# A change to a kernel

A Trainium2 kernel in Tile for eight cores. Each change is traced through the code before it is run; then its result is given, and at the end why.

## The inputs

From the reference program:

~~~python
D_MODEL = 2048
BATCH = 1
SEQ = 512
DEPTH = 1
D_MIX = D_MODEL
NSA_HEADS = 16
NSA_KV_GROUPS = 4
NSA_REP = NSA_HEADS // NSA_KV_GROUPS
HEAD_DIM = 64
NSA_WIDTH = NSA_HEADS * HEAD_DIM
GMLP_WIDTH = D_MIX - NSA_WIDTH
GMLP_GROUPS = 8
GMLP_GROUP_DIM = GMLP_WIDTH // GMLP_GROUPS
GMLP_CHUNK = 128
CMP_BLOCK = 32
CMP_STRIDE = 16
CMP_HIDDEN = 256
SEL_BLOCK = 64
SEL_TOPK = 16
WINDOW = 512
Q_BLOCK = 128
N_BRANCH = 3
Q_COLS = NSA_WIDTH
KV_COLS = NSA_KV_GROUPS * HEAD_DIM
GATE_COLS = NSA_HEADS * N_BRANCH
IN_COLS = Q_COLS + 6 * KV_COLS + GATE_COLS + 2 * GMLP_WIDTH
D_FF = 5632
CONV_WIDTH = 3
NORM_EPS = 1e-6
LN_EPS = 1e-5
NEG_BIG = -1e30
SEL_BIG = 1e9
kernel_name = "hybrid_nsa_gmlp_convffn"
_drawn_inputs = setup_float32
def setup_float32(seed: int = 0) -> dict:
    key = jax.random.key(0)
    ks = jax.random.split(key, 18)
    f32 = jnp.float32
    nrm = lambda k, shape, s: jax.random.normal(k, shape, f32) * s
    return {
        "x": nrm(ks[0], (BATCH, SEQ, D_MODEL), 1.0),
        "attn_norm_w": 1.0 + nrm(ks[1], (D_MODEL,), 0.02),
        "w_in": nrm(ks[2], (D_MODEL, IN_COLS), D_MODEL ** -0.5),
        "q_norm_w": 1.0 + nrm(ks[3], (HEAD_DIM,), 0.02),
        "k_norm_w": 1.0 + nrm(ks[4], (N_BRANCH, HEAD_DIM), 0.02),
        "cmp_pos": nrm(ks[5], (2, CMP_BLOCK, HEAD_DIM), 0.1),
        "cmp_w1": nrm(ks[6], (2, CMP_BLOCK * HEAD_DIM, CMP_HIDDEN), (CMP_BLOCK * HEAD_DIM) ** -0.5),
        "cmp_w2": nrm(ks[7], (2, CMP_HIDDEN, HEAD_DIM), CMP_HIDDEN ** -0.5),
        "gmlp_ln_w": 1.0 + nrm(ks[8], (GMLP_WIDTH,), 0.02),
        "gmlp_ln_b": nrm(ks[9], (GMLP_WIDTH,), 0.02),
        "spatial_w": nrm(ks[10], (GMLP_GROUPS, GMLP_CHUNK, GMLP_CHUNK), 0.5 * GMLP_CHUNK ** -0.5),
        "spatial_b": 1.0 + nrm(ks[11], (GMLP_GROUPS, GMLP_CHUNK), 0.1),
        "w_out": nrm(ks[12], (D_MIX, D_MODEL), D_MIX ** -0.5),
        "ffn_norm_w": 1.0 + nrm(ks[13], (D_MODEL,), 0.02),
        "w_up": nrm(ks[14], (D_MODEL, 2 * D_FF), D_MODEL ** -0.5),
        "conv_w": nrm(ks[15], (CONV_WIDTH, 2 * D_FF), CONV_WIDTH ** -0.5),
        "conv_b": nrm(ks[16], (2 * D_FF,), 0.02),
        "w_down": nrm(ks[17], (D_FF, D_MODEL), D_FF ** -0.5),
    }
def setup_float32(seed=0):
    import zlib
    import numpy as np
    out = dict(_drawn_inputs(seed))
    spreads = {}
    factors = {'attn_norm_w': 4.316,
     'q_norm_w': 8.0,
     'k_norm_w': 8.0,
     'gmlp_ln_w': 8.0,
     'gmlp_ln_b': 8.0,
     'ffn_norm_w': 4.065,
     'conv_b': 4.262}
    for name, (base, spread) in spreads.items():
        noise = np.random.default_rng([zlib.crc32(name.encode()), seed]).standard_normal(out[name].shape)
        drawn = base * np.exp(spread * noise) if base else spread * noise
        out[name] = jnp.asarray(drawn.astype(out[name].dtype))
    for name, factor in factors.items():
        out[name] = (out[name] * factor).astype(out[name].dtype)
    return out
def setup_inputs():
    return {k: jnp.asarray(v).astype(jnp.bfloat16) for k, v in setup_float32(0).items()}
~~~

## The kernel

This version passes the check below. Parts that the changes do not touch are left out, as marked.

~~~python
import numpy as np
import concourse.bass as bass
from concourse import mybir
AF = mybir.ActivationFunctionType
ALU = mybir.AluOpType
AX = mybir.AxisListType
BF = mybir.dt.bfloat16
F16 = mybir.dt.float16
F32 = mybir.dt.float32
EIGHT = ("core_a", "core_b", "hbm")
NEG = -1e30
C_G = (2.0 / np.pi) ** 0.5
def input_shard_spec():
    return {
        "w_out": (None, EIGHT),
        "w_down": (None, EIGHT),
        "spatial_w": (EIGHT, None, None),
        "spatial_b": (EIGHT, None),
        "gmlp_ln_w": (EIGHT,),
        "gmlp_ln_b": (EIGHT,),
        "ffn_norm_w": (EIGHT,),
    }
# ... lines 23 to 45 left out
def kernel(tc, ins, outs):
    nc = tc.nc
    V, S, G, PE, SP = nc.vector, nc.scalar, nc.gpsimd, nc.tensor, nc.sync
# ... lines 49 to 54 left out
    ):
        def T(pool, shape, dt, name, **kw):
            return pool.tile(shape, dt, name=name, **kw)
        def PA(shape, dt=F32, tag="A"):
            ctr[0] += 1
            tot = 512 if dt == F32 else 1024
            t = ps.tile([128, tot], dt, name=f"ps{ctr[0]}", tag=tag)
            v = t[:, : int(np.prod(shape[1:]))]
            if len(shape) == 3:
                v = v.rearrange("p (a b) -> p a b", a=shape[1])
            if len(shape) == 4:
                v = v.rearrange("p (a b c) -> p a b c", a=shape[1], b=shape[2])
            return v
        def W(shape, dt, name, bufs=2, pool=None):
            ctr[0] += 1
            return (pool or wk).tile(shape, dt, name=f"{name}_{ctr[0]}", tag=name, bufs=bufs)
# ... lines 71 to 92 left out
        def bcast(dst, src, pat):
            s = next(sem)
            inc = cc.remote_dma_broadcast_einops(dst, src, remote_sem=s, repeat=pat)
            return lambda: cc.wait_inc(s, inc, acquire=[dst])
        ET = mybir.EngineType
# ... lines 98 to 102 left out
        id16 = T(per, [128, 128], F16, "id16")
        id32 = T(per, [128, 128], F32, "id32")
        ones32 = T(per, [128, 128], F32, "ones32")
        onesb = T(per, [128, 2], BF, "onesb")
        vr1 = T(per, [8, 128], BF, "vr1")
        vrB = T(per, [24, 128], BF, "vrB")
        vr2 = T(per, [128, 128], BF, "vr2")
        vc1 = T(per, [128, 8], F32, "vc1")
        vcB = T(per, [128, 24], F32, "vcB")
        vc2 = T(per, [128, 64], F32, "vc2")
        identb, mask_t = cb[:, 0:128], cb[:, 128:256]
        trim, tcm, mct = cb[:, 256:768], cb[:, 768:896], cb[:, 896:1408]
        x = ins["x"]
        win = ins["w_in"].rearrange("(k p) n -> p k n", p=128)
        pid = SP.partition_id()
        grp = pid // 2
        c_par, c_i16, c_i32, c_kr, c_qr = _consts()
        d_par = nc.inline_tensor(c_par.reshape(4, 128))
        d_i16 = nc.inline_tensor(c_i16)
        d_i32 = nc.inline_tensor(c_i32)
        d_kr = nc.inline_tensor(c_kr)
        d_qr = nc.inline_tensor(c_qr)
# ... lines 125 to 128 left out
        QA = T(wk, [128, 2, 512], F16, "QA")
        QB = T(wk, [128, 2, 512], F16, "QB")
        KS = T(wk, [128, 512], F16, "KS")
        KW = T(wk, [128, 512], F16, "KW")
        KC = T(wk, [128, 128], F16, "KC")
# ... lines 134 to 140 left out
        wi = T(early, [128, 16, 582], BF, "wi")
        w1 = T(early, [128, 16, 256], BF, "w1")
        xTs = [
            x1g[i][:].rearrange("p r t c -> p (r t c)").bitcast(F16).rearrange("p (t k) -> p t k", k=8) for i in range(2)
        ]
        xo = T(early, [128, 1024], BF, "xo")
        xoT = [T(early, [128, 64, 8], F16, f"xoT{i}") for i in range(2)]
        pair = T(early, [128, 128], F32, "pair")
        wz = T(early, [128, 256], BF, "wz")
        def ld(dst, src):
            SP.dma_start(out=dst, in_=src)
        def wi_load(lo, off, n):
            ld(wi[:, :, lo : lo + n], win[:, :, bass.ds(off, n)])
        half_neg = T(per, [128, 8], F32, "half_neg")
        V.memset(wz[:], 0.0)
        V.memset(half_neg[:], -0.5)
        ld(xo[0:64, :], x[0, bass.ds(pid * 64, 64), 0:1024])
        S.dma_start(out=xo[64:128, :], in_=x[0, bass.ds(spid * 64, 64), 1024:2048])
        G.dma_start(out=id16[:], in_=d_i16[:, :])
        V.memset(cb[:, 128:], 0.0)
        anwb = T(early, [128, 1024], BF, "anwb")
        for i in range(2):
            G.dma_start(
                out=anwb[64 * i : 64 * i + 64, :],
                in_=ins["attn_norm_w"][1024 * i : 1024 * i + 1024].partition_broadcast(64),
            )
        G.affine_select(
            mask_t, mask_t, pattern=[[1, 128]], base=0, channel_multiplier=-1, compare_op=ALU.is_ge, fill=NEG
        )
        G.affine_select(
            trim[:, 384:512], trim[:, 384:512], pattern=[[-1, 128]], base=0, channel_multiplier=1,
            compare_op=ALU.is_ge, fill=NEG,
        )
        t3 = tcm.rearrange("p (b n) -> p b n", n=32)
        G.affine_select(
            t3, t3, pattern=[[128, 4], [-16, 32]], base=-31, channel_multiplier=1, compare_op=ALU.is_ge, fill=NEG
        )
        G.affine_select(mct, mct, pattern=[[1, 512]], base=-31, channel_multiplier=-16, compare_op=ALU.is_ge, fill=NEG)
        wact = T(per, [128, 1], BF, "wact")
        S.activation(wact[:], wz[:, 0:1], AF.Gelu_apprx_tanh)
        V.memset(QA[64:128], 0.0)
        V.memset(QB[0:64], 0.0)
        V.memset(KC[0:64, :], 0.0)
        V.memset(ones32[:], 1.0)
        V.memset(onesb[:], 1.0)
        ld(vr1[2:4, :], d_par[bass.ds(par * 2, 2), :])
        ld(vr1[4:6, :], ins["ffn_norm_w"].rearrange("(r c) -> r c", c=128))
        wi_load(0, grp * 64 + par * 256 + 1536, 64)
        wi_load(64, grp * 64 + par * 256 + 2048, 64)
        wi_load(128, grp * 64 + par * 256 + 1024, 64)
        def gate(ap):
            ld(scr[0:1, ntok[0] : ntok[0] + 1], ap if ap.dtype == BF else ap.bitcast(BF)[:, 0:1])
            ntok[0] += 1
        scr = T(per, [128, 64], BF, "scr")
        ntok = [0]
        last = []
        def bulk(dst, src, lim=2):
            if len(last) >= lim:
                prev = last.pop(0)
                ld(scr[0:1, ntok[0] : ntok[0] + 1], prev)
                ntok[0] += 1
            ld(dst, src)
            d2 = dst[0:1]
            while len(d2.shape) > 2:
                d2 = d2[:, 0]
            last.append(d2[:, 0:1])
        def loads2():
            wi_load(192, pid * 128, 128)
            wi_load(320, pid * 6 + 2560, 6)
            ld(KS[64:128, :], d_kr[:, 0:512])
            ld(KW[0:64, :], d_kr[:, 512:1024])
            ld(QA[67:69], d_qr[bass.ds(pid * 2, 2), :].rearrange("s (a c) -> s a c", a=2))
            ld(QB[3:5], d_qr[bass.ds(pid * 2, 2), :].rearrange("s (a c) -> s a c", a=2))
            for k in range(0, 16, 8):
                ld(wi[:, k : k + 8, 326:454], win[:, k : k + 8, bass.ds(pid * 128 + 3632, 128)])
        def loads_w1(k):
            ld(w1[:, k : k + 8], ins["cmp_w1"].rearrange("i (c p) n -> p i c n", p=128)[:, bass.ds(par, 1), k : k + 8])
        def loads2b():
            ld(w2[:], ins["cmp_w2"].rearrange("i (c p) n -> p i c n", p=128)[:, bass.ds(par, 1)])
            ld(KC[64:128, :], d_kr[:, 1024:1152])
            ld(spw[:], ins["spatial_w"][0])
            ld(lnb_bc[:], ins["gmlp_ln_b"][:].partition_broadcast(128))
            ld(sb_bc[:], ins["spatial_b"].rearrange("o d -> (o d)").partition_broadcast(128))
        def loads2c():
            for k in range(0, 16, 8):
                bulk(wi[:, k : k + 8, 454:582], win[:, k : k + 8, bass.ds(pid * 128 + 2608, 128)])
        wor = ins["w_out"].rearrange("(k p) n -> p k n", p=128)
        wup = ins["w_up"].rearrange("(k p) n -> p k n", p=128)
        def loads3():
            for q in (2, 3, 0, 1):
                bulk(wo[:, q * 4 : q * 4 + 4], wor[:, q * 4 : q * 4 + 4], 4)
            ld(xs[:], x[0].rearrange("(b p) n -> p b n", p=128)[:, :, bass.ds(pid * 256, 256)])
        def wu1_load(q, half):
            bulk(
                wu1[:, q * 4 : q * 4 + 4, half * 384 : half * 384 + 384],
                wup[:, q * 4 : q * 4 + 4, bass.ds(pid * 704 + 5632 * half, 384)],
                3,
            )
        def gld(dst, src):
            G.dma_start(out=dst, in_=src)
        def late_small():
            for half in range(2):
                o = gpid * 704 + 5632 * half
                for w in range(3):
                    a = ins["conv_w"][w][bass.ds(o, 640)].rearrange("(r c) -> r c", c=128)
                    gld(vr2[w * 10 + half * 5 : w * 10 + half * 5 + 5, :], a)
                cs = slice(64 * half, 64 * half + 64)
                gld(vr2[30:33, cs], ins["conv_w"][:, bass.ds(o + 640, 64)])
                gld(vr2[33 + half * 5 : 38 + half * 5, :], ins["conv_b"][bass.ds(o, 640)].rearrange("(r c) -> r c", c=128))
                gld(vr2[43:44, cs], ins["conv_b"][bass.ds(o + 640, 64)].rearrange("(o c) -> o c", o=1))
            gld(id32[:], d_i32[:, :])
        def rsqrt(dst, ss, eps):
            n = ss.shape[-1]
            m_ = W([128, 8], F32, "rs", 4)
            V.tensor_scalar(m_[:, 0:n], ss, eps, None, ALU.add)
            G.tensor_tensor(dst, m_[:, 0:n], half_neg[:, 0:n], ALU.pow)
        CX = T(early, [128, 513], F16, "CX")
        VT = T(wk, [128, 4, 2, 65], F16, "VT")
        V.memset(VT[:], 1.0)
        VC = T(wk, [128, 65], F16, "VC")
        V.memset(VC[:], 0.0)
        V.memset(VC[0:32, 64:65], 1.0)
        uT = T(wk, [128, 512], F16, "uT")
        vg = T(wk, [128, 4, 128], F16, "vg")
        lns = T(wk, [128, 4, 2], F32, "lns")
        gat = T(wk, [128, 4, 6], F32, "gat")
        hidT = T(early, [128, 2, 128], F16, "hidT")
        V.memset(hidT[:], 0.0)
        tokq = [T(early, [128, 2, 256], F16, f"tokq{i}") for i in range(2)]
        for i in range(2):
            V.memset(tokq[i][:], 0.0)
        pxs, pqs = {}, {}
        pay = T(early, [128, 4, 128], F16, "pay")
        kct = T(early, [128, 128], F16, "kct")
        V.memset(kct[:], 0.0)
        kcx = T(early, [64, 96], F16, "kcx")
        V.memset(kcx[:], 0.0)
        mt = [T(wk, [128, 2, 2, 128], F16, f"mt{h}") for h in range(2)]
        for h in range(2):
            V.memset(mt[h][:], 0.0)
        mx = [T(wk, [128, 2, 2, 3], F32, f"mx{h}") for h in range(2)]
        def warm(n):
            p_ = PA([128, 512], tag="A")
            for _ in range(n):
                PE.matmul(p_[:, 0:256], wz[:, 0:128], wz[:], start=True, stop=True)
        warm(10)
        for i in range(2):
            V.tensor_tensor(pair[:, 64 * i : 64 * i + 64], id16[:, 0:64], id16[:, 64:128], ALU.add)
        ss2 = T(early, [128, 2], F32, "ss2")
        xj = T(early, [128, 1024], BF, "xj")
        S.activation(xj[:, 0:512], xo[:, 0:512], AF.Square, accum_out=ss2[:, 0:1])
        V.tensor_tensor_reduce(
            out=xj[:, 512:1024], in0=xo[:, 512:1024], in1=xo[:, 512:1024], op0=ALU.mult, op1=ALU.add,
            scale=1.0, scalar=0.0, accum_out=ss2[:, 1:2],
        )
        for i in range(2):
            cs = slice(64 * i, 64 * i + 64)
            S.dma_start(out=vr1[0:1, cs], in_=ins["q_norm_w"].rearrange("(o d) -> o d", o=1))
            S.dma_start(out=vr1[1:2, cs], in_=ins["k_norm_w"][1 + i : 2 + i, :])
        ss = T(early, [128, 1], F32, "ss1")
        V.tensor_tensor(ss[:], ss2[:, 0:1], ss2[:, 1:2], ALU.add)
        warm(8)
        psx = PA([128, 2], tag="B")
        PE.matmul(psx[:, 0:1], pair[:], ss[:], start=True, stop=True)
        warm(8)
        xm = T(early, [128, 1024], F16, "xm")
        xr = T(early, [128, 1], F32, "xr")
        rsqrt(xr[:], psx[:, 0:1], 2048e-6)
        V.tensor_tensor(xm[:], xo[:], anwb[:], ALU.mult)
        xd = T(early, [128, 128], F16, "xd")
        V.tensor_scalar(xd[:], id16[:], xr[:, 0:1], 2048.0**0.5, ALU.mult, ALU.mult)
        V.tensor_copy(identb, id16[:])
        w_x = []
        for q in range(2):
            p_ = PA([128, 4, 2, 64], tag="A")
            for j in range(4):
                k = 4 * q + j
                PE.matmul(
                    p_.rearrange("p k i t -> p k (i t)")[:, j], xm[:, k * 128 : k * 128 + 128], xd[:], start=True, stop=True
                )
            for i in range(2):
                src = p_[:, :, i].rearrange("p k t -> p t k")
                dst = xoT[i][:, :, 4 * q : 4 * q + 4]
                if q:
                    V.tensor_copy(dst, src)
                else:
                    S.copy(dst, src)
        for i in range(2):
            w_x.append(
                bcast(
                    xTs[i].rearrange("p (r t) k -> p r (t k)", r=8), xoT[i][:].rearrange("p t k -> p (t k)"),
                    "R p c -> S p R c",
                )
            )
        for w in w_x:
            w()
        gpid = G.partition_id()
        gpar = gpid % 2
        gslot = (gpid // 2) * 2
        G.dma_start(
            out=vrB[0:16, :], in_=ins["cmp_pos"].rearrange("i (c l) d -> (i c) (l d)", l=2)[bass.ds(gpar * 16, 16), :]
        )
        for i in range(2):
            cs = slice(64 * i, 64 * i + 64)
            G.dma_start(out=vrB[16:17, cs], in_=ins["k_norm_w"][0:1, :])
        G.dma_start(out=vrB[17:18, :], in_=ins["gmlp_ln_w"].rearrange("(o d) -> o d", o=1))
        gate(xoT[0][0:1, 0, 7:8])
        gate(xoT[1][0:1, 0, 7:8])
        loads2()
        def blk_x(b, k):
            return xTs[k // 8][:, b * 128 : b * 128 + 128, k % 8]
        def proj_x(b, lo, hi):
            if lo == 0:
                pxs[b] = PA([128, 192])
            for k in range(lo, hi):
                PE.matmul(pxs[b], blk_x(b, k), wi[:, k, 0:192], start=k == 0, stop=k == 15)
        def proj_q(h, i):
            p_ = PA([128, 134], tag="A")
            pqs[h, i] = p_
            for k in range(16):
                PE.matmul(p_, blk_x(2 * h + i, k), wi[:, k, 192:326], start=k == 0, stop=k == 15)
# ... lines 362 to 378 left out
        def cx1(b):
            p_ = pxs[b]
            r = stats([p_[:, 0:128]])[0]
            tcx = W([128, 128], F16, "tokc", 4, early)
            pxv = W([128, 128], F32, "pxv", 4, early)
            S.activation(pxv[:], p_[:, 0:128], AF.Copy, scale=vc1[:, 2:3])
            S.copy(tcx[:].rearrange("p (o d) -> p o d", o=2), p_[:, 128:192].unsqueeze(1).broadcast_to((128, 2, 64)))
            st_["x", b] = (r, tcx, pxv)
        def cx1b(b):
            r, tcx, pxv = st_["x", b]
            tx = W([128, 128], F16, "tokx", 4, early)
            V.tensor_tensor(
                tx[:].rearrange("p (a d) -> p a d", a=2), pxs[b][:, 0:128].rearrange("p (a d) -> p a d", a=2),
                r[:].unsqueeze(2).broadcast_to((128, 2, 64)), ALU.mult,
            )
            st_["tx", b] = tx
        def cx2(h):
            pc = PA([128, 2, 128], tag="B")
            st_["c2", h] = pc
            for i in range(2):
                PE.matmul(pc[:, i], st_["x", 2 * h + i][1][:], id16[:], start=True, stop=True)
            for i in range(2):
                pk = PA([128, 128], tag="B")
                PE.matmul(pk, st_["tx", 2 * h + i][:], id16[:], start=True, stop=True)
                st_["x2", 2 * h + i] = pk
        def cx3(h):
            for i in range(2):
                b = 2 * h + i
                V.scalar_tensor_tensor(pay[:, b], st_["x2", b], kcol[:, 0:1], st_["x", b][2][:], ALU.mult, ALU.add)
        def cx4(h):
            pc = st_["c2", h]
            o = h * 256
            S.copy(CX[0:64, o + 1 : o + 257], pc[0:64].rearrange("p b t -> p (b t)"))
            S.copy(CX[64:128, o : o + 256], pc[64:128].rearrange("p b t -> p (b t)"))
        def cq1(h, i):
            st_["q", h, i] = stats([pqs[h, i][:, 0:128]])[0]
        def cq1g(h):
            for i in range(2):
                S.activation(gat[:, 2 * h + i], pqs[h, i][:, 128:134], AF.Tanh, scale=0.5)
        def cq1b(h):
            for i in range(2):
                V.tensor_tensor(
                    tokq[h][:, i, 64:192].rearrange("p (a d) -> p a d", a=2),
                    pqs[h, i][:, 0:128].rearrange("p (a d) -> p a d", a=2),
                    st_["q", h, i][:].unsqueeze(2).broadcast_to((128, 2, 64)), ALU.mult,
                )
        def cq2(h):
# ... lines 426 to 428 left out
            for a in range(2):
                for i in range(2):
                    PE.matmul(pa[:, a, i], tq[:, i, 64 + 64 * a : 192 + 64 * a], id16[:], start=True, stop=True)
            for a in range(2):
                for i in range(2):
                    PE.matmul(pb[:, a, i], tq[:, i, 64 * a : 128 + 64 * a], id16[:], start=True, stop=True)
            hs = slice(h * 256, h * 256 + 256)
            S.activation(QA[0:64, :, hs], pa[0:64].rearrange("p a i t -> p a (i t)"), AF.Copy, scale=qw8_t[0:64, 0:1])
            dst, src = QB[64:128, :, hs], pb[64:128].rearrange("p a i t -> p a (i t)")
            if h:
                S.activation(dst, src, AF.Copy, scale=qw8_t[64:128, 0:1])
            else:
                V.tensor_scalar(dst, src, qw8_t[64:128, 0:1], None, ALU.mult)
        def kv_in(h):
            hs = slice(h * 256, h * 256 + 256)
            S.copy(KS[0:64, hs], kvg[h][0:64, bass.ds(vslot, 1), :].rearrange("p o c -> p (o c)"))
            G.tensor_copy(KW[64:128, hs], kvg[h][64:128, bass.ds(gslot, 1), :].rearrange("p o c -> p (o c)"))
        def vt_in(h):
            G.tensor_copy(
                VT[:, 2 * h : 2 * h + 2, :, 0:64],
                kvg[h][:, bass.ds(gslot + 1, 1), :].rearrange("p o (b a d) -> p (o b) a d", b=2, a=2),
            )
        def gates():
            g = gat[:].rearrange("p b c -> p (b c)")
            G.tensor_scalar(g, g, 0.5, 0.5, ALU.mult, ALU.add)
        def proj_v(b, lo=0, hi=16):
            if lo == 0:
                st_["v", b] = PA([128, 128])
            p_ = st_["v", b]
            for k in range(lo, hi):
                PE.matmul(p_, blk_x(b, k), wi[:, k, 326:454], start=k == 0, stop=k == 15)
            if hi == 16:
                S.activation(vg[:, b], p_, AF.Gelu_apprx_tanh, accum_out=lns[:, b, 0:1])
                j_ = W([128, 128], BF, "vsq", 2, early)
                S.activation(j_[:], vg[:, b], AF.Square, accum_out=lns[:, b, 1:2])
        ups_ = {}
        def proj_u(h, lo, hi):
            if lo == 0:
                ups_["u", h] = PA([128, 256])
            for k in range(lo, hi):
                PE.matmul(
                    ups_["u", h], wi[:, k, 454:582], xTs[k // 8][:, 256 * h : 256 * h + 256, k % 8],
                    start=k == 0, stop=k == 15,
                )
        def post_u1(h):
            p_ = ups_["u", h]
            us = W([128, 256], F32, "us", 2, early)
            t = W([128, 256], F32, "gel", 2, early)
            ups_["t", h] = us, t
            V.tensor_copy(us[:], p_)
            V.tensor_tensor(t[:], us[:], us[:], ALU.mult)
            V.tensor_scalar(t[:], t[:], C_G * 0.044715, C_G, ALU.mult, ALU.add)
            V.tensor_tensor(t[:], t[:], us[:], ALU.mult)
        def post_u2(h):
            us, t = ups_["t", h]
            S.activation(t[:], t[:], AF.Tanh)
            V.scalar_tensor_tensor(uT[:, 256 * h : 256 * h + 256], t[:], 1.0, us[:], ALU.add, ALU.mult)
        def compress0():
            pb = PA([128, 2], tag="B")
            for ct in range(2):
                for c in range(16):
                    PE.matmul(
                        pb[:, ct : ct + 1], w1[:, c, ct * 128 : ct * 128 + 128], posb[:, c : c + 1], start=c == 0, stop=c == 15
                    )
            cbias = T(early, [128, 2], F32, "cbias")
            st_["cb"] = cbias
            S.copy(cbias[:], pb)
        def compress():
            nn = 31
            ph = PA([128, 2, 32], tag="B")
            st_["ph"] = ph
            for ct in range(2):
                for c in range(16):
                    PE.matmul(
                        ph[:, ct, 0:nn], w1[:, c, ct * 128 : ct * 128 + 128],
                        CX[:, 1 + 2 * c : 1 + 2 * c + 16 * nn - 15 : 16], start=c == 0, stop=c == 15,
                    )
        def compress1():
            for ct in range(2):
                S.activation(
                    hidT[:, ct, 0:31], st_["ph"][:, ct, 0:31], AF.Gelu_apprx_tanh, bias=st_["cb"][:, ct : ct + 1]
                )
        def compress2():
            pk = PA([128, 64], tag="B")
            st_["pk"] = pk
            for ct in range(2):
                PE.matmul(pk, hidT[:, ct, :], w2[:, ct], start=ct == 0, stop=ct == 1)
            j_ = W([128, 64], F32, "kcj", 1, early)
            ss = W([128, 1], F32, "kcss")
            S.activation(j_[:], pk, AF.Square, accum_out=ss[:])
            st_["css"] = ss
        def compress2b():
            r = W([128, 1], F32, "kcr")
            m_ = W([128, 1], F32, "kcm")
            G.tensor_scalar(m_[:], st_["css"][:], 64e-6, None, ALU.add)
            G.tensor_tensor(r[:], m_[:], half_neg[:, 0:1], ALU.pow)
            S.copy(kcx[0:32, 32:96], st_["pk"][0:32, :])
            st_["c"] = r
        def compress3():
            r = st_["c"]
            S.activation(kct[:, 0:64], st_["pk"], AF.Copy, scale=r[:, 0:1])
            pt = PA([128, 128], tag="B")
            PE.matmul(pt, kct[:], id16[:], start=True, stop=True)
            S.activation(kcx[0:64, 0:32], pt[0:64, 0:32], AF.Copy, scale=kn8[0:64, 0:1])
        def cc_in():
            G.tensor_copy(KC[0:64, 0:32], ccg[:, bass.ds(gslot, 1), 0:32].rearrange("p o c -> p (o c)"))
            G.tensor_copy(VC[0:32, 0:64], ccg[0:32, bass.ds(gslot + 1, 1), 32:96].rearrange("p o c -> p (o c)"))
        oT = [T(wk, [128, 256], BF, f"oT{h}") for h in range(2)]
        KQ = ((KS, QA), (KW, QB))
        def att_s(h, a, i):
            b = 2 * h + i
            bs = slice(b * 128, b * 128 + 128)
            nk = (b + 1) * 128
            for br, (K, Q) in enumerate(KQ):
                p_ = PA([128, 512], tag="B")
                PE.matmul(p_[:, 0:nk], Q[:, a, bs], K[:, 0:nk], start=True, stop=True)
                j_ = W([128, 512], BF, "sj", 3, early)
                V.tensor_tensor_reduce(
                    out=j_[:, 0:nk], in0=p_[:, 0:nk], in1=trim[:, 512 - nk : 512], op0=ALU.add, op1=ALU.max,
                    scale=1.0, scalar=-3e38, accum_out=mx[h][:, a, i, br : br + 1],
                )
        def att_sc(h):
            p_ = PA([128, 4, 32], tag="B")
            for a in range(2):
                for i in range(2):
                    b = 2 * h + i
                    bs = slice(b * 128, b * 128 + 128)
                    PE.matmul(p_[:, 2 * a + i], QA[:, a, bs], KC[:, 0:32], start=True, stop=True)
            for a in range(2):
                for i in range(2):
                    j_ = W([128, 32], BF, "scj", 3, early)
                    V.tensor_tensor_reduce(
                        out=j_[:], in0=p_[:, 2 * a + i], in1=tcm[:, h * 64 + 32 * i : h * 64 + 32 * i + 32],
                        op0=ALU.add, op1=ALU.max, scale=1.0, scalar=-3e38, accum_out=mx[h][:, a, i, 2:3],
                    )
        def att_t(h):
            hs = slice(h * 256, h * 256 + 256)
            V.tensor_scalar(mt[h][:, :, :, 64:67], mx[h][:], -60000.0, -1.0, ALU.max, ALU.mult)
            V.tensor_scalar(mt[h][:, :, :, 0:3], mx[h][:], -60000.0, -1.0, ALU.max, ALU.mult)
        def att_t1(h):
            pms = []
            for _ in range(2):
                pm = PA([128, 4, 128], F16, tag="B")
                for a in range(2):
                    for i in range(2):
                        PE.transpose(pm[:, 2 * a + i], mt[h][:, a, i], id16[:])
                pms.append(pm)
            st_["pm", h] = pms
        def att_t2(h):
            p0, p1 = st_["pm", h]
            hs = slice(h * 256, h * 256 + 256)
            S.copy(QA[64:67, :, hs], p0[64:67].rearrange("p (a i) q -> p a (i q)", a=2))
            V.tensor_copy(QB[0:3, :, hs], p1[0:3].rearrange("p (a i) q -> p a (i q)", a=2))
        PT = {}
        def att_e(h, a, br, j0):
            blocks = (2 * h, 2 * h + 1)
            hs = slice(h * 256, h * 256 + 256)
            K, Q = KQ[br]
            if j0 == 0:
                PT[h, a, br] = W([128, 4, 256], F16, "PT", 4) if h else W([128, 2, 256], F16, "PT0", 4, early)
            pt = PT[h, a, br]
            p_ = PA([128, 2, 256], tag="B")
            for j in (j0, j0 + 1):
                ks_ = K[:, j * 128 : j * 128 + 128]
                o_ = p_[:, j - j0]
                if j < blocks[0]:
                    PE.matmul(o_, ks_, Q[:, a, hs], start=True, stop=True)
                elif j == blocks[0]:
                    PE.matmul(o_, ks_, Q[:, a, hs], start=True, stop=False)
                    PE.matmul(o_[:, 0:128], identb, mask_t, start=False, stop=True)
                else:
                    bs = slice(blocks[1] * 128, blocks[1] * 128 + 128)
                    PE.matmul(o_[:, 0:128], ks_, Q[:, a, bs], start=True, stop=False)
                    PE.matmul(o_[:, 0:128], identb, mask_t, start=False, stop=True)
            n = 512 if j0 < blocks[0] else 384
            S.activation(
                pt[:, j0 : j0 + 2].rearrange("p a b -> p (a b)")[:, 0:n], p_.rearrange("p a b -> p (a b)")[:, 0:n], AF.Exp
            )
        def att_ec(h):
            hs = slice(h * 256, h * 256 + 256)
            p_ = PA([128, 2, 256], tag="B")
            for a in range(2):
                PE.matmul(p_[:, a], KC[:], QA[:, a, hs], start=True, stop=False)
                PE.matmul(p_[:, a], identb, mct[:, hs], start=False, stop=True)
            pt = W([128, 2, 256], F16, "PTc", 1) if h else W([128, 2, 256], F16, "PTc0", 1, early)
            S.activation(pt[:], p_, AF.Exp)
            PT[h, 2] = pt
        def att_o(h):
            pos = []
            for i in range(2):
                b = 2 * h + i
                po = PA([128, 6, 65], tag="A")
                pos.append(po)
                for a in range(2):
                    for br in range(2):
                        for j in range(b + 1):
                            if j < 2 * h + 1:
                                l = PT[h, a, br][:, j, i * 128 : i * 128 + 128]
                            else:
                                l = PT[h, a, br][:, j, 0:128]
                            PE.matmul(po[:, 2 + 2 * br + a], l, VT[:, j, br], start=j == 0, stop=j == b)
                for a in range(2):
                    PE.matmul(po[:, a], PT[h, 2][:, a, i * 128 : i * 128 + 128], VC[:], start=True, stop=True)
            cf = W([128, 2, 6], F32, "cf")
            o1s = [W([128, 6, 64], F16, "o1", 2) for _ in range(2)]
            for i in range(2):
                V.tensor_scalar(cf[:, i], pos[i][:, :, 64], 1e-30, None, ALU.max)
            V.reciprocal(cf[:], cf[:])
            for i in range(2):
                V.tensor_tensor(
                    cf[:, i].rearrange("p (r a) -> p r a", a=2), cf[:, i].rearrange("p (r a) -> p r a", a=2),
                    gat[:, 2 * h + i].rearrange("p (a r) -> p r a", a=2), ALU.mult,
                )
            st_["om", h] = (pos, cf, o1s)
        def att_om(h):
            pos, cf, o1s = st_["om", h]
            for i in range(2):
                V.tensor_tensor(
                    o1s[i][:], pos[i][:, :, 0:64], cf[:, i].unsqueeze(2).broadcast_to((128, 6, 64)), ALU.mult
                )
            st_["o1", h] = o1s
        def att_o2(h):
            pT = PA([128, 2, 128], tag="B")
            for i in range(2):
                o1 = st_["o1", h][i][:].rearrange("p (r a) d -> p r (a d)", r=3)
                for r in range(3):
                    PE.matmul(pT[:, i], o1[:, r], id16[:], start=r == 0, stop=r == 2)
            S.copy(oT[h][:], pT.rearrange("p i t -> p (i t)"))
        wT = T(wk, [128, 128], F16, "wT")
        GC = T(wk, [128, 128], F32, "GC")
        def gmlp_setup0():
            sm = W([128, 128], F16, "spm", 1, early)
            G.affine_select(sm[:], spw[:], pattern=[[-1, 128]], base=0, channel_multiplier=1, compare_op=ALU.is_ge, fill=0.0)
            st_["sm"] = sm
        def gmlp_setup():
            sm = st_["sm"]
            p_ = PA([128, 128], F16, tag="B")
            PE.transpose(p_, sm[:], id16[:])
            V.tensor_copy(wT[:], p_)
        def gmlp_setup2():
            p2 = PA([128, 128], tag="B")
            PE.matmul(p2, lnb_bc[:], wT[:], start=True, stop=True)
            V.tensor_tensor(GC[:], p2, sb_bc[:], ALU.add)
            V.tensor_scalar(GC[:], GC[:], 0.5, None, ALU.mult)
        bT = [T(wk, [128, 256], BF, f"bT{h}") for h in range(2)]
        lnm = {}
        def gmlp_stats():
            st = W([128, 8], F32, "lst")
            V.tensor_reduce(st[:], lng[:].rearrange("p r c -> p c r"), AX.X, ALU.add)
            s3 = st[:].rearrange("p (b s) -> p b s", s=2)
            mu = T(wk, [128, 4], F32, "mu")
            V.tensor_scalar(mu[:], s3[:, :, 0], 1.0 / 1024, None, ALU.mult)
            mu2 = W([128, 4], F32, "mu2")
            V.tensor_tensor(mu2[:], mu[:], mu[:], ALU.mult)
            var = W([128, 4], F32, "var")
            V.scalar_tensor_tensor(var[:], s3[:, :, 1], 1.0 / 1024, mu2[:], ALU.mult, ALU.subtract)
            r = T(wk, [128, 4], F32, "lr")
            rsqrt(r[:], var[:], 1e-5)
            lnm["mu"], lnm["r"] = mu, r
        def gmlp1():
            mu, r = lnm["mu"], lnm["r"]
            st_["vh"] = []
            for b in range(4):
                vh = W([128, 128], F16, "vh", 4)
                V.tensor_scalar(vh[:], vg[:, b], mu[:, b : b + 1], r[:, b : b + 1], ALU.subtract, ALU.mult)
                st_["vh"].append(vh)
        def gmlp2():
            p_ = PA([128, 4, 128], tag="B")
            for b in range(4):
                PE.matmul(p_[:, b], st_["vh"][b][:], wT[:], start=True, stop=True)
            t = W([128, 4, 128], F16, "gt", 1)
            V.scalar_tensor_tensor(
                t[:], p_, lnw_h[:, 0:1], GC[:].unsqueeze(1).broadcast_to((128, 4, 128)), ALU.mult, ALU.add
            )
            st_["gt"] = t
        def gmlp(h):
            t = st_["gt"]
            V.tensor_tensor(
                bT[h][:], t[:, 2 * h : 2 * h + 2].rearrange("p a b -> p (a b)"), uT[:, 256 * h : 256 * h + 256], ALU.mult
            )
# ... lines 709 to 713 left out
        def wout_part(h, ct, part, mid=None):
            cs = slice(ct * 128, ct * 128 + 128)
            if (h, ct) not in wps:
                wps[h, ct] = PA([128, 256])
                first = True
                p_ = wps[h, ct]
                for R in range(8):
                    if part == "a":
                        PE.matmul(p_, wo[:, R, cs], mixA[h][:, R], start=R == 0, stop=False)
                    else:
                        PE.matmul(p_, wo[:, 8 + R, cs], mixB[h][:, R], start=R == 0, stop=False)
                for i in range(2):
                    PE.matmul(p_[:, i * 128 : i * 128 + 128], xs[:, 2 * h + i, cs], identb, start=False, stop=False)
                return
            p_ = wps[h, ct]
            for R in range(8):
                if part == "a":
                    PE.matmul(p_, wo[:, R, cs], mixA[h][:, R], start=False, stop=R == 7)
                else:
                    PE.matmul(p_, wo[:, 8 + R, cs], mixB[h][:, R], start=False, stop=R == 7)
            if ct == 0:
                sqx[h] = W([128, 2, 256], BF, "x1sq", 2)
            V.tensor_scalar(x1w[h][:, ct], p_, vc1[:, 4 + ct : 5 + ct], None, ALU.mult)
            if mid:
                mid()
            bcast(x1g[h][:, :, ct], x1w[h][:, ct], "R p c -> S p R c")()
            S.activation(sqx[h][:, ct], p_, AF.Square)
            S.copy(x1r[h][:, ct], p_)
        def x1ss(h):
            sq = sqx[h]
            p2 = PA([128, 2], tag="B")
            for i in range(2):
                for ct in range(2):
                    PE.matmul(p2[:, i : i + 1], sq[:, ct, i * 128 : i * 128 + 128], onesb[:, 0:1], start=ct == 0, stop=ct == 1)
            V.tensor_copy(sst[h][:], p2)
        R2 = [T(per, [128, 256], F32, f"R2{h}") for h in range(2)]
        def r2(h):
            s = W([128, 2], F32, "r2s")
            V.tensor_reduce(s[:], ssg[h][:].rearrange("p r c -> p c r"), AX.X, ALU.add)
            r = W([128, 2], F32, "r2r")
            rsqrt(r[:], s[:], 2048e-6)
            p_ = PA([128, 256], tag="B")
            for i in range(2):
                d = W([128, 128], F32, "r2d")
                V.tensor_scalar(d[:], id32[:], r[:, i : i + 1], 2048.0**0.5, ALU.mult, ALU.mult)
                PE.matmul(p_[:, i * 128 : i * 128 + 128], ones32[:], d[:], start=True, stop=True)
            V.tensor_copy(R2[h][:], p_)
        warm(34)
        for b in range(4):
            proj_x(b, 0, 8)
        qw8_t = T(per, [128, 1], F32, "qw8")
        kcol = T(per, [128, 1], F32, "kcol")
        pv = PA([128, 8], F32, tag="B")
        PE.matmul(pv[:, 0:6], vr1[0:6, :], id16[0:6, 0:6], start=True, stop=True)
        V.tensor_copy(vc1[:, 0:6], pv[:, 0:6])
        V.tensor_copy(qw8_t[:], vc1[:, 0:1])
        V.scalar_tensor_tensor(kcol[:], vc1[:, 1:2], 8.0, vc1[:, 3:4], ALU.mult, ALU.mult)
        lnw_h = T(per, [128, 1], F32, "lnw_h")
        kn8 = T(per, [128, 1], F32, "kn8")
        posb = T(per, [128, 16], BF, "posb")
        def setupB():
            pv = PA([128, 24], F32, tag="B")
            PE.matmul(pv[:, 0:18], vrB[0:18, :], id16[0:18, 0:18], start=True, stop=True)
            V.tensor_copy(vcB[:, 0:18], pv[:, 0:18])
            V.tensor_scalar(lnw_h[:], vcB[:, 17:18], 0.5, None, ALU.mult)
            V.tensor_scalar(kn8[:], vcB[:, 16:17], 8.0, None, ALU.mult)
            V.tensor_copy(posb[:], vcB[:, 0:16])
        for b in range(2):
            proj_x(b, 8, 16)
            cx1(b)
        proj_x(2, 8, 16)
        cx1(2)
        cx1b(0)
        cx1b(1)
        proj_x(3, 8, 16)
        cx2(0)
        cx3(0)
        w_k0 = bcast(kvg[0], pay[:, 0:2].rearrange("p b c -> p (b c)"), "R p c -> S p R c")
        gate(pay[0:1, 1, 0:1])
        loads_w1(0)
        w_k0()
        cx1(3)
        cx4(0)
        proj_q(0, 0)
        cx1b(2)
        cq1(0, 0)
        cx1b(3)
        proj_q(0, 1)
        cq1(0, 1)
        cx2(1)
        cx3(1)
        w_k1 = bcast(kvg[1], pay[:, 2:4].rearrange("p b c -> p (b c)"), "R p c -> S p R c")
        w_k1()
        gate(pay[0:1, 3, 0:1])
        loads_w1(8)
        loads2b()
        loads2c()
        loads3()
        cx4(1)
        cq1b(0)
        cq1g(0)
        proj_q(1, 0)
        cq1(1, 0)
        cq2(0)
        setupB()
        kv_in(0)
        proj_q(1, 1)
        att_s(0, 0, 0)
        cq1(1, 1)
        kv_in(1)
        att_s(0, 0, 1)
        cq1b(1)
        proj_v(0)
        cq1g(1)
        att_s(0, 1, 0)
        cq2(1)
        att_s(0, 1, 1)
        gates()
        vt_in(0)
        vt_in(1)
        proj_v(1)
        att_s(1, 0, 0)
        compress0()
        compress()
        compress1()
        att_s(1, 0, 1)
        compress2()
        compress2b()
        proj_v(2)
        gmlp_setup0()
        att_s(1, 1, 0)
        proj_v(3, 0, 8)
        compress3()
        w_cc = bcast(ccg, kcx[:], "R p c -> S p R c")
        w_cc()
        gate(kcx[0:1, 0:2])
        for q in range(3):
            for half in range(2):
                wu1_load(q, half)
        att_s(1, 1, 1)
        proj_v(3, 8, 16)
        w_ln = bcast(lng[:], lns[:].rearrange("p b s -> p (b s)"), "R p c -> S p R c")
        S.activation(wact[:], wz[:, 0:1], AF.Exp)
        gmlp_setup()
        proj_u(0, 0, 8)
        cc_in()
        att_sc(0)
        att_t(0)
        gmlp_setup2()
        proj_u(0, 8, 16)
        att_t1(0)
        att_t2(0)
        w_ln()
        gmlp_stats()
        att_sc(1)
        att_t(1)
        att_e(0, 0, 0, 0)
        att_e(0, 0, 1, 0)
        late_small()
        gmlp1()
        proj_u(1, 0, 2)
        att_e(0, 1, 0, 0)
        att_e(0, 1, 1, 0)
        att_t1(1)
        att_t2(1)
        gmlp2()
        att_ec(0)
        post_u1(0)
        att_e(1, 0, 0, 0)
        att_e(1, 0, 0, 2)
        proj_u(1, 2, 5)
        att_o(0)
        post_u2(0)
        gmlp(0)
        w_b0 = bcast(mixB[0], bT[0][:], "R p c -> S p R c")
        w_b0()
        gate(bT[0][0:1, 0:1])
        wu1_load(3, 0)
        att_om(0)
        att_e(1, 0, 1, 0)
        att_e(1, 0, 1, 2)
        proj_u(1, 5, 10)
        for j0 in (0, 2):
            att_e(1, 1, 0, j0)
        att_ec(1)
        proj_u(1, 10, 13)
        att_e(1, 1, 1, 0)
        att_o2(0)
        w_a0 = bcast(mixA[0], oT[0][:], "R p c -> S p R c")
        w_a0()
        gate(oT[0][0:1, 0:1])
        wu1_load(3, 1)
        proj_u(1, 13, 16)
        post_u1(1)
        att_e(1, 1, 1, 2)
        post_u2(1)
        gmlp(1)
        w_b1 = bcast(mixB[1], bT[1][:], "R p c -> S p R c")
        w_b1()
        wout_part(0, 0, "b")
        att_o(1)
        att_om(1)
        wout_part(0, 1, "b")
        def tail_a1():
            att_o2(1)
            w_a1 = bcast(mixA[1], oT[1][:], "R p c -> S p R c")
            w_a1()
        wout_part(0, 0, "a", tail_a1)
        early_cm.__exit__(None, None, None)
        late_cm = tc.sbuf_pool(name="late", bufs=1)
        late = late_cm.__enter__()
        wu2 = T(late, [128, 16, 640], BF, "wu2")
        wd = T(late, [128, 40, 256], BF, "wd")
        wd5 = T(late, [128, 4, 256], BF, "wd5")
        actp = [T(late, [128, 6, 256], BF, f"actp{h}") for h in range(2)]
        mg = [T(late, [128, 4, 256], BF, f"mg{h}") for h in range(2)]
        wout_part(0, 1, "a")
        for ct in range(2):
            wout_part(1, ct, "b")
            if ct == 0:
                x1ss(0)
                w_s0 = bcast(ssg[0][:], sst[0][:], "R p c -> S p R c")
                w_s0()
            wout_part(1, ct, "a")
        pv2 = PA([128, 64], F32, tag="B")
        PE.matmul(pv2[:, 0:44], vr2[0:44, :], id16[0:44, 0:44], start=True, stop=True)
        V.tensor_copy(vc2[:, 0:44], pv2[:, 0:44])
        G.memset(tail[:], 0.0)
        gate(x1w[1][0:1, 0, 0:1])
        for half in range(2):
            for q in range(4):
                bulk(
                    wu2[:, q * 4 : q * 4 + 4, half * 256 : half * 256 + 256],
                    wup[:, q * 4 : q * 4 + 4, bass.ds(pid * 704 + 5632 * half + 384, 256)],
                )
        for half in range(2):
            bulk(wu2[:, :, 512 + 64 * half : 576 + 64 * half], wup[:, :, bass.ds(pid * 704 + 5632 * half + 640, 64)])
        wdr = ins["w_down"].rearrange("(r x) n -> r x n", r=8)
        for r_ in range(8):
            bulk(wd[:, r_ * 5 : r_ * 5 + 5, :], wdr[r_, 0:640, :].rearrange("(j p) n -> p j n", p=128))
        for half in range(2):
            SP.dma_start(
                out=wd5[64 * half : 64 * half + 64],
                in_=wdr.rearrange("(m t) x n -> t x m n", t=2)[half, 640:704],
            )
        ups = {}
        def vcol(w, ti):
            c = w * 10 + ti if ti < 10 else 30 + w
            return vc2[:, c : c + 1]
        def up_cols(j):
            if j < 3:
                return [(wu1, j * 128, 128), (wu1, 384 + j * 128, 128)]
            if j < 5:
                return [(wu2, (j - 3) * 128, 128), (wu2, 256 + (j - 3) * 128, 128)]
            return [(wu2, 512, 128)]
        def up_mm(h, j, mid=None):
            cols = up_cols(j)
            n = len(cols)
            p_ = PA([128, n, 256])
            ups[h, j] = p_
            for i, (w, c, m_) in enumerate(cols):
                if i and mid:
                    mid()
                for n_, k in enumerate((*range(0, 16, 2), *range(1, 16, 2))):
                    PE.matmul(
                        p_[:, i], w[:, k, c : c + 128], x1g[h][:, k // 2, k % 2], start=n_ == 0, stop=n_ == 15
                    )
# ... lines 981 to 997 left out
        def up_post2(h, j):
            tl, cv, hbs = upc[h, j]
            for w in (1, 2):
                for ti, c, hb in zip(tl, cv, hbs):
                    V.scalar_tensor_tensor(c[:], hb[:, w : w + 256], vcol(w, ti), c[:], ALU.mult, ALU.add)
            sg = W([128, 256], BF, "sg", 3, late)
            upc[h, j] = (sg, cv)
            if len(tl) == 2:
                S.activation(sg[:], cv[0][:], AF.Silu)
            else:
                S.activation(sg[0:64], cv[0][0:64], AF.Silu)
        def up_post3(h, j):
            sg, cv = upc[h, j]
            if j < 5:
                V.tensor_tensor(actp[h][:, j], sg[:], cv[1][:], ALU.mult)
            else:
                V.tensor_tensor(actp[h][0:64, j], sg[0:64], cv[0][64:128], ALU.mult)
        def up_b(h, j):
            if j == 2:
                bcast(ag0[h], actp[h][:, 0:3], "R p t c -> S p R t c")()
            if j == 4:
                bcast(ag1[h], actp[h][:, 3:5], "R p t c -> S p R t c")()
            if j == 5:
                bcast(ag2[h], actp[h][0:64, 5], "R p c -> S p R c")()
        dps = {}
        def down_a(h, i, lo=0, hi=256):
            bs = slice(i * 128, i * 128 + 128)
            p_ = PA([128, hi - lo])
            dps[h, i, lo] = p_
            first = True
            for R in range(8):
                for j in range(3):
                    PE.matmul(p_, ag0[h][:, R, j, bs], wd[:, R * 5 + j, lo:hi], start=first, stop=False)
                    first = False
            for ct in range(lo // 128, hi // 128):
                o = ct * 128 - lo
                PE.matmul(p_[:, o : o + 128], x1r[h][:, ct, bs], identb, start=False, stop=False)
        def merge(h):
            a2 = ag2[h].rearrange("p (m t) c -> p m t c", t=2)
            V.tensor_copy(mg[h][0:64], a2[:, :, 0])
            V.tensor_copy(mg[h][64:128], a2[:, :, 1])
        def down_b(h, i, lo=0, hi=256, store=True):
            b = 2 * h + i
            bs = slice(i * 128, i * 128 + 128)
            p_ = dps[h, i, lo]
            for R in range(8):
                for j in range(2):
                    PE.matmul(p_, ag1[h][:, R, j, bs], wd[:, R * 5 + 3 + j, lo:hi], start=False, stop=False)
            for m_ in range(4):
                PE.matmul(p_, mg[h][:, m_, bs], wd5[:, m_, lo:hi], start=False, stop=m_ == 3)
            op = W([128, hi - lo], BF, f"outp{hi - lo}", 2)
            V.tensor_copy(op[:], p_)
# ... lines 1050 to 1055 left out
        def ss1():
            x1ss(1)
            bcast(ssg[1][:], sst[1][:], "R p c -> S p R c")()
# ... lines 1059 to 1089 left out
~~~

## The check

Each version is built for the chip and then run in the instruction-level simulator with its race detector on. The run must end, and the outputs must be finite and agree with the reference within bounds. A version can fail by a data race, a semaphore race, a deadlock, NaN or inf, wrong values, a read of memory that it has not written, or a refusal by the build. The simulator fills memory that was never written with NaN and refuses most reads of bytes that still belong to an earlier tile. Tile gives a tile its slot at its first write; tiles of one tag take their slots in the order in which the code first writes them, while other ready work may be reordered; a deadlock over slots is found when the kernel is built.

## Change 1, to the kernel above

~~~diff
--- before.py
+++ after.py
@@ -594,16 +594,19 @@
                 if j < blocks[0]:
                     PE.matmul(o_, ks_, Q[:, a, hs], start=True, stop=True)
                 elif j == blocks[0]:
-                    PE.matmul(o_, ks_, Q[:, a, hs], start=True, stop=False)
-                    PE.matmul(o_[:, 0:128], identb, mask_t, start=False, stop=True)
+                    PE.matmul(o_, ks_, Q[:, a, hs], start=True, stop=True)
                 else:
                     bs = slice(blocks[1] * 128, blocks[1] * 128 + 128)
-                    PE.matmul(o_[:, 0:128], ks_, Q[:, a, bs], start=True, stop=False)
-                    PE.matmul(o_[:, 0:128], identb, mask_t, start=False, stop=True)
+                    PE.matmul(o_[:, 0:128], ks_, Q[:, a, bs], start=True, stop=True)
             n = 512 if j0 < blocks[0] else 384
             S.activation(
                 pt[:, j0 : j0 + 2].rearrange("p a b -> p (a b)")[:, 0:n], p_.rearrange("p a b -> p (a b)")[:, 0:n], AF.Exp
             )
+            if j0 == blocks[0]:
+                dg = pt[:, j0 : j0 + 2, 0:128]
+                G.affine_select(
+                    dg, dg, pattern=[[0, 2], [1, 128]], base=0, channel_multiplier=-1, compare_op=ALU.is_ge, fill=0.0
+                )
         def att_ec(h):
             hs = slice(h * 256, h * 256 + 256)
             p_ = PA([128, 2, 256], tag="B")
@@ -831,6 +834,7 @@
         gates()
         vt_in(0)
         vt_in(1)
+        late_small()
         proj_v(1)
         att_s(1, 0, 0)
         compress0()
@@ -869,7 +873,6 @@
         att_t(1)
         att_e(0, 0, 0, 0)
         att_e(0, 0, 1, 0)
-        late_small()
         gmlp1()
         proj_u(1, 0, 2)
         att_e(0, 1, 0, 0)
~~~

### Trace

1. The diff, hunk by hunk.
 - `att_e`, `j == blocks[0]`: the second matmul, adding `mask_t` through `identb`, is removed. The remaining matmul becomes `start=True, stop=True`. Touches the "B" PSUM tile `p_`.
 - `att_e`, the `else` arm: the same removal for columns 0:128 of the second slot.
 - `att_e`, after the `Exp`: a new GpSimd `affine_select`, in place on `pt[:, j0:j0+2, 0:128]`, F16, with zero fill.
 - Main sequence: `late_small()` moves from after `att_e(0, 0, 1, 0)` to after `vt_in(1)`. Touches `vr2`, `id32` and the GpSimd DMA queue.

2. Does PSUM accumulation survive the shorter groups? For h=0, j0=0, slot 0 is written by one matmul over 256 columns and slot 1 by one over 128. For h=1, j0=0, j=0 and 1 take the unchanged arm; j0=2 takes the changed arms. Slots 0 and 1 occupy disjoint columns of a 2 KiB bank. The second `start=True` clears bits, not data, by the Trainium skill's PSUM page, and nothing accumulates into slot 0 afterwards. This closes.

3. Does the select cover the right elements? `blocks` is (0, 1) or (2, 3), so `if j0 == blocks[0]` fires at j0=0 for h=0 and j0=2 for h=1. In slot 0, columns 0:128 are the queries of block `blocks[0]` against the same key block. In slot 1, they are query block `blocks[1]` against its own keys. Columns 128:256 of slot 0 pair later queries with earlier keys and need no mask. The predicate is q - k >= 0, with `pattern=[[0, 2], [1, 128]]` and `channel_multiplier=-1`. `mask_t` is built with the same `[[1, 128]]`, -1 and `is_ge`. The geometry closes.

4. Is every selected byte written, and is the operand legal? `n = 384` covers slot 0 in full and slot 1 columns 0:128, so `dg` is written by the `Exp`. `pt` is a `wk` or `early` SBUF tile, so GpSimd does not touch PSUM. `att_o` reads `PT[h, a, br]` after the select in program order, and Tile tracks that dependency across engines. No race or unwritten read follows.

5. Does the early `late_small` read or write anything too soon? `gpid` is assigned before `loads2`. `vr2` and `id32` are `per` tiles; the printed readers are `pv2` and `r2`, both far later. Rows 0:44 are still filled by the same transfers: 0:30, 30:33, 33:43 and 43. Later GpSimd work such as `gmlp_setup0` now follows these transfers; that costs time, and the printed lines show no wait from them back to later work. This closes.

6. What does `Exp` now receive at a future key? The row maximum comes from `in1=trim[:, 512 - nk : 512]`, whose last 128 columns carry `NEG` above the diagonal. `att_t` negates it and `att_t2` places it in `QA[64:67]` and `QB[0:3]`. So the maximum subtracted belongs to allowed keys only. Before, a forbidden score had -1e30 added before `Exp`. Now it is score minus causal maximum, with no upper bound of zero.

7. How large can that be? `cq1b` scales q by the result of `stats`, which is left out; `qw8_t` is `q_norm_w`, and `kcol` is `k_norm_w * 8` times a row of `d_par`. If `stats` gives the inverse norm, as the factor 8 suggests, q has norm about 8 with weights of 8, while k has norm about 64. The score is then about 512 times a cosine of spread 1/8, a spread near 64. The constants `c_qr` and `c_kr` are left out, but they would have to cancel this spread to matter. For query 0, one key sets the maximum while 127 future keys in its block remain. Differences beyond 100 are expected.

8. What does `Exp` write? `pt` is F16, with a limit of 65504, passed at an exponent near 11.1. An exponent above about 88.7 also overflows fp32. Both branches, both `a` and all four diagonal blocks therefore produce inf in `pt` in many early rows.

9. Does the select erase it? `fill=0.0` replaces forbidden positions, so if it is a true selection, `att_o` sees finite weights and the final values agree. Allowed positions stay at or below about 1. The inf nonetheless exists between the `Exp` and the select, and is read by the GpSimd instruction. The check names NaN or inf; the Trainium skill does not say how `affine_select` treats an inf input.

10. Weighing. Geometry, accumulation, write coverage and the moved loads close. The one open fault is the unbounded exponent at masked positions, reached first at `att_e(0, 0, 0, 0)`. With these large norm weights overflow is close to certain on any schedule. The forecast is inf on the way, with a remaining chance of passing because the zero fill removes it before any product.

Verdict before the run: it produces NaN or inf (chance of passing: 30 in 100).

### Result

The version produced NaN or inf.

~~~text
concourse.bass_interp.WorkerFailure: Worker process crashed during simulation: 2 (exit code 1), 3 (exit code 1), 4 (exit code 1), 5 (exit code 1), 6 (exit code 1), 7 (exit code 1), 8 (exit code 1)
Worker 2 raised bass_rust.NonfiniteError: dt.float32@ps142_1024_set:[[512, 128], [1, 384]]_acted has 124 nonfinite elements, 0.25227864583333337%
(The other workers' errors are in this exception's `raised`, and on stderr.)
~~~

## Trying a fix

Steps 6 to 8 found it. Worker 2's `ps142` has the 384 columns of `n = 384`: 124 of 49152 fp32 `Exp` results are nonfinite, before `affine_select`. Diagonal scores need an upper bound before `Exp`; a later select cannot supply it, and restored mask matmuls would undo the change.

~~~diff
--- before.py
+++ after.py
@@ -599,4 +599,6 @@
                     bs = slice(blocks[1] * 128, blocks[1] * 128 + 128)
                     PE.matmul(o_[:, 0:128], ks_, Q[:, a, bs], start=True, stop=True)
+            if j0 == blocks[0]:
+                V.tensor_scalar(p_[:, :, 0:128], p_[:, :, 0:128], 10.0, None, ALU.min)
             n = 512 if j0 < blocks[0] else 384
             S.activation(
~~~

The bound caps each diagonal `Exp` at about 22026, below the F16 limit of 65504, and the select then zeroes future keys. Allowed scores exceed zero only by the rounding of the maximum, so 10 likely leaves them alone. The clamp touches only columns the matmuls wrote and adds no tile. Remaining risks are the earlier `late_small` and the in-place select, whose results the stopped run never reached; both traced clean. Chance of passing: 85 in 100.

The patched version passed the check.

The run confirms that the bound before `Exp` removes the nonfinite result, and that the in-place select and the earlier `late_small` pass together with it; it was not run on a chip. The patch cures the fault. It keeps the mask matmuls out, but each diagonal tile now needs a Vector instruction between the matmuls and `Exp`. No run tested the value 10.0 against others; the claim that allowed scores stay below it rests on left-out lines.

## Why change 1 failed

The rule that decides the case comes from the message: the simulator rejects a nonfinite activation result at once, before `G.affine_select(... fill=0.0)` can replace it. Before the change, the deleted `PE.matmul(o_[:, 0:128], identb, mask_t, start=False, stop=True)` protected these lines: it added -1e30 at future keys, so `Exp` gave 0 there. Whether the select would turn an inf into 0.0 on a chip was not run.

The trace in hindsight. Steps 6 to 9 decided it. The result settles the doubt left by step 7's dependence on the left-out `stats`, `c_qr` and `c_kr`: the overflow is real, and in fp32, not only at F16's 65504. It also settles step 9: the nonfinite intermediate is enough to fail. Step 8's extent, "all four diagonal blocks", is not shown, because the message names one tile. The patched version keeps the select and the moved `late_small()` and passes, which agrees with the geometry, coverage and moved loads of steps 2 to 5.

To carry over. When a causal mask moves from before an Exp to a zero fill after it, check whether the subtracted maximum covers the masked positions too; if it covers only allowed keys, bound the masked exponent against overflow of fp32 and of the output's type at the input scale used.
